# A change to a kernel

A Trainium2 kernel in raw Bass. Each change is traced through the code before it is run; then its result is given, and at the end why.

## The inputs

From the reference program:

~~~python
D_MODEL = 1024
BATCH = 1
SEQ = 256
DEPTH = 1
N_BRANCH = 4
BRANCH_W = D_MODEL // 4
HEAD_DIM = 64
POOL_WINDOWS = (2, 4, 8, 16)
POOL_GROUP = BRANCH_W // len(POOL_WINDOWS)
FOX_HEADS = BRANCH_W // HEAD_DIM
DSA_HEADS = BRANCH_W // HEAD_DIM
IDX_HEADS = 4
IDX_DIM = 64
DSA_TOPK = 256
CONV_W = 31
CONV_CH = BRANCH_W
N_GROUPS = 4
EXPERTS_PER_GROUP = 4
N_EXPERTS = N_GROUPS * EXPERTS_PER_GROUP
TOP_K_INNER = 2
D_FF_EXPERT = D_MODEL // 2
Q_BLOCK = 128
LN_EPS = 1e-5
NEG_INF = -1e30
DEEPNORM_ALPHA = (2.0 * DEPTH) ** 0.25
DEEPNORM_BETA = (8.0 * DEPTH) ** -0.25
SPLIT_SIZES = (
    BRANCH_W,
    FOX_HEADS * HEAD_DIM,
    FOX_HEADS * HEAD_DIM,
    FOX_HEADS * HEAD_DIM,
    FOX_HEADS,
    DSA_HEADS * HEAD_DIM,
    HEAD_DIM,
    HEAD_DIM,
    IDX_HEADS * IDX_DIM,
    IDX_DIM,
    IDX_HEADS,
    2 * CONV_CH,
    N_BRANCH * D_MODEL,
)
P_TOTAL = sum(SPLIT_SIZES)
kernel_name = "hybrid_pool_fox_dsa_conv_hmoe_deepnorm"
def setup_inputs(seed: int = 0) -> dict:
    key = jax.random.key(seed)
    ks = jax.random.split(key, 32)
    L, D = DEPTH, D_MODEL
    f32 = jnp.float32
    nrm = lambda k, shape, s: (jax.random.normal(k, shape, f32) * s)
    return {
        "x": nrm(ks[0], (BATCH, SEQ, D), 1.0),
        "ln_in_g": 1.0 + nrm(ks[1], (D,), 0.05),
        "ln_in_b": nrm(ks[2], (D,), 0.05),
        "w_in": nrm(ks[3], (L, D, P_TOTAL), D ** -0.5),
        "b_forget": 3.0 + nrm(ks[4], (L, FOX_HEADS), 0.5),
        "b_gate": nrm(ks[5], (L, N_BRANCH * D), 0.1),
        "pool_w": nrm(ks[6], (L, len(POOL_WINDOWS), POOL_GROUP, POOL_GROUP), POOL_GROUP ** -0.5),
        "pool_scale": 1.0 + nrm(ks[7], (L, BRANCH_W), 0.1),
        "conv_dw": nrm(ks[8], (L, CONV_W, CONV_CH), CONV_W ** -0.5),
        "conv_b": nrm(ks[9], (L, CONV_CH), 0.02),
        "conv_ln_g": 1.0 + nrm(ks[10], (L, CONV_CH), 0.05),
        "conv_ln_b": nrm(ks[11], (L, CONV_CH), 0.05),
        "w_branch": nrm(ks[12], (L, N_BRANCH, BRANCH_W, D), BRANCH_W ** -0.5),
        "w_out": nrm(ks[13], (L, D, D), D ** -0.5 * DEEPNORM_BETA),
        "ln1_g": 1.0 + nrm(ks[14], (L, D), 0.05),
        "ln1_b": nrm(ks[15], (L, D), 0.05),
        "router_g": nrm(ks[16], (L, D, N_GROUPS), D ** -0.5),
        "router_g_b": nrm(ks[17], (L, N_GROUPS), 0.01),
        "router_e": nrm(ks[18], (L, D, N_EXPERTS), D ** -0.5),
        "router_e_b": nrm(ks[19], (L, N_EXPERTS), 0.01),
        "expert_w_gate": nrm(ks[20], (L, N_EXPERTS, D, D_FF_EXPERT), D ** -0.5),
        "expert_w_up": nrm(ks[21], (L, N_EXPERTS, D, D_FF_EXPERT), D ** -0.5),
        "expert_w_down": nrm(ks[22], (L, N_EXPERTS, D_FF_EXPERT, D), D_FF_EXPERT ** -0.5 * DEEPNORM_BETA),
        "ln2_g": 1.0 + nrm(ks[23], (L, D), 0.05),
        "ln2_b": nrm(ks[24], (L, D), 0.05),
    }
def setup_inputs(seed=0):
    import zlib
    import numpy as np
    out = dict(_drawn_inputs(seed))
    spreads = {}
    factors = {'b_forget': 37.096,
     'b_gate': 3.403,
     'conv_b': 5.38,
     'conv_ln_g': 3.383,
     'conv_ln_b': 5.323,
     'router_g_b': 24.32,
     'router_e_b': 24.201}
    for name, (base, spread) in spreads.items():
        noise = np.random.default_rng([zlib.crc32(name.encode()), seed]).standard_normal(out[name].shape)
        drawn = base * np.exp(spread * noise) if base else spread * noise
        out[name] = __import__('jax').numpy.asarray(drawn.astype(out[name].dtype))
    for name, factor in factors.items():
        out[name] = (out[name] * factor).astype(out[name].dtype)
    return out
~~~

## The kernel

This version passes the check below. Parts that the changes do not touch are left out, as marked.

~~~python
import concourse.bass as bass
from concourse import mybir
from contextlib import ExitStack
def hybrid_trunk_kernel(nc: bass.Bass, a: dict, out: bass.AP):
    F32 = mybir.dt.float32
    I32 = mybir.dt.int32
    ALU = mybir.AluOpType
    ACT = mybir.ActivationFunctionType
    AX = mybir.AxisListType
    P = 128
    T, D = a["x"].shape[1], a["x"].shape[2]
    TB = T // P
    KC = D // P
    HALF = 512
# ... lines 15 to 24 left out
    DFF = a["expert_w_gate"].shape[3]
    FC = DFF // P
    PAIRS = NE // 2
    GROUPS = NE // 4
    BODY = 4
    CAP = 64
# ... lines 31 to 57 left out
    for name, src in (("ln_in_g", a["ln_in_g"].rearrange("(c p) -> c p", p=P)),
                      ("ln_in_b", a["ln_in_b"].rearrange("(c p) -> c p", p=P)),
                      ("conv_dw", a["conv_dw"][0].rearrange("w (c p) -> (w c) p", p=P)),
                      ("pool_scale", a["pool_scale"][0].rearrange("(c p) -> c p", p=P)),
                      ("conv_b", a["conv_b"][0].rearrange("(c p) -> c p", p=P)),
                      ("conv_ln_g", a["conv_ln_g"][0].rearrange("(c p) -> c p", p=P)),
# ... lines 64 to 72 left out
    with ctx:
        def sb(name, shape, dt=F32):
            return ctx.enter_context(nc.sbuf_tensor(name, shape, dt))
        def sem(name):
            return ctx.enter_context(nc.semaphore(name))
        SLOTS = 6
        RING = 8
# ... lines 80 to 87 left out
        def early(part, shape, rows=P):
# ... lines 89 to 116 left out
        slot_no = sb("slot_no", [P, CAP])
# ... lines 118 to 126 left out
        gx = sb("gx", [P, 2, KC])
# ... lines 128 to 160 left out
        xg = early(2, [KC, 2 * P])
# ... lines 162 to 165 left out
        yT = xg
# ... lines 167 to 170 left out
        wcur = rounded[RING][:, wcur_at:wcur_at + TB * 4].rearrange("p (t i e) -> p t i e", t=TB, i=2)
        wslot = early(2, [1])
        silu_g = early(2, [DFF])
        assert place[2] <= KC * HALF
        moe_r = rounded[RING + 1]
        moe_at = [0]
        def moe_rounded(n):
            moe_at[0] += n
            return moe_r[:, moe_at[0] - n:moe_at[0]]
        disp = moe_rounded(TB * 4 * CAP).rearrange("p (t e s) -> p t e s", t=TB, e=4)
        comb = moe_rounded(2 * TB * P).rearrange("p (i n) -> p i n", i=2)
        yhi = moe_rounded(D)
        ylo = moe_rounded(D)
        place[2] = KC * HALF + moe_at[0]
        hexp = early(2, [DFF])
        hexT = early(2, [FC * P])
        MERGED_IN = (2, 3, 0, 7)
        h1lo = rounded[RING + 2][:, 0:TB * D].rearrange("p (t n) -> p t n", t=TB)
        h1hi = rounded[RING + 2][:, TB * D:2 * TB * D].rearrange("p (t n) -> p t n", t=TB)
        def by_rows(t):
            return work[:, t, :].rearrange("p (j q i) -> p j i q", i=4, q=P)
        def part_rows(part, t):
            return part[:, t, :].rearrange("p (j i q) -> p j i q", i=4, q=P)
        npass_f = sb("npass_f", [P, 8])
        npass_i = sb("npass_i", [P, 2], I32)
        acc = hn
        bank = ctx.enter_context(nc.psum_tensor("bank", [P, 8, HALF], F32))
# ... lines 198 to 204 left out
        s_slot = [sem(f"slot{i}_loaded") for i in range(RING)]
# ... lines 206 to 281 left out
        s_lnA = sem("layer1_params_scaled")
        s_re = sem("router_exp_argument")
        s_rex = sem("router_exp_done")
        s_mask = sem("expert_mask_ready")
        s_rank = sem("ranks_in_psum")
        s_tot = sem("expert_totals_in_psum")
# ... lines 288 to 297 stand in the diff
        m_g0 = sem("expert_gate_first_chunks_used")
        m_g = sem("expert_gate_in_psum")
        m_u0 = sem("expert_up_first_chunks_used")
        m_u = sem("expert_up_in_psum")
        m_silu = sem("expert_silu_done")
        m_h = sem("expert_hidden_ready")
# ... lines 304 to 313 left out
        m_acc = sem("residual_sum_begun_or_added_to")
# ... lines 315 to 327 left out
        FIRST = [0] * RING
        LOADED, BEFORE, last_in = {}, {}, {}
        for name, (s, transfers) in FRONT.items():
            FIRST[s] += 16 * transfers
            LOADED[name] = FIRST[s]
            BEFORE[name] = last_in.get(s)
            last_in[s] = name
        def slot(name, cols=HALF):
            return ring[:, SLOT[name], 0:KC * cols].rearrange("p (k n) -> p k n", n=cols)
        def loaded(eng, name):
            eng.wait_ge(s_slot[SLOT[name]], LOADED[name])
        def rounded_slot(s):
            return rounded[s][:, :].rearrange("p (k n) -> p k n", n=HALF)
        hT_part = [rounded[0][:, i * KC * T:(i + 1) * KC * T].rearrange("p (k t) -> p k t", t=T)
                   for i in range(2)]
        WB_PART = [(1, SLOT["wb0"]), (RING + 3, SLOT["wb1"])]
        br_part = [rounded[RING + 2][:, i * KC * T:(i + 1) * KC * T].rearrange("p (n c t) -> p n c t", n=NB, c=2)
# ... lines 345 to 348 left out
        def merged_part(c, part):
            at = ((2 + part) * 4 + c % 4) * T
            return rounded[RING + c // 4][:, at:at + T]
        QUARTER = KC * HALF // 4
# ... lines 353 to 363 left out
        EXPERT_SLOT = (5, 6, 7, 2, 1, 3, 0, 4)
        def expert_slot(s):
            return ring[:, s, :].rearrange("p (e n) -> p e n", e=2)
        def expert_part(pair, part):
            e = slice(2 * pair, 2 * pair + 2)
            w, half = (e_down, part - 4) if part >= 4 else ((e_gate, e_up)[part % 2], part // 2)
            return w[:, e, half, :]
        PART_USED = (m_g0, m_u0, m_g, m_u, m_d0, m_y)
        def load_part(eng, n, halves=range(2)):
            s = EXPERT_SLOT[n % RING]
            src = expert_part(*divmod(n, 6))
            for e in halves:
                eng.dma_start(expert_slot(s)[:, e], src[:, e]).then_inc(s_slot[s], 8 * 2)
        @block.sync
        def _(sp):
# ... lines 379 to 382 left out
            sp.dma_start(d[:, :, 0:n], w_in[:, :, col["iq"]:col["iq"] + n]).then_inc(s_slot[0], 16)
            sp.dma_start(d[:, :, n:n + DH], w_in[:, :, col["dk"]:col["dk"] + DH]).then_inc(s_slot[0], 16)
            d = slot("s_dsa", DSAC)
            at = 0
            for name in ("dq", "dv", "iw", "ff"):
                n = sizes[name]
                sp.dma_start(d[:, :, at:at + n], w_in[:, :, col[name]:col[name] + n]).then_inc(s_slot[1], 16)
                at += n
            sp.dma_start(slot("s_fox"), w_in[:, :, col["fq"]:col["fq"] + 2 * BW]).then_inc(s_slot[2], 16)
            v = slot("s_val")
            sp.dma_start(v[:, :, 0:BW], w_in[:, :, col["pool"]:col["pool"] + BW]).then_inc(s_slot[3], 16)
            sp.dma_start(v[:, :, BW:2 * BW], w_in[:, :, col["fv"]:col["fv"] + BW]).then_inc(s_slot[3], 16)
            sp.dma_start(slot("s_conv"), w_in[:, :, col["conv"]:col["conv"] + 2 * BW])\
                .then_inc(s_slot[4], 16)
            for t in range(8):
# ... lines 398 to 400 left out
                sp.dma_start(slot(f"g{t}"), w_in[:, :, c:c + HALF]).then_inc(s_slot[SLOT[f"g{t}"]], 16)
            for dq in range(2):
                slot_free(sp, f"wb{dq}")
                sp.dma_start(slot(f"wb{dq}"), w_br[:, :, dq * HALF:(dq + 1) * HALF])\
                    .then_inc(s_slot[SLOT[f"wb{dq}"]], 16)
            for j in range(2):
                slot_free(sp, f"wo{j}")
                sp.dma_start(slot(f"wo{j}"), w_out[:, :, j * HALF:(j + 1) * HALF])\
                    .then_inc(s_slot[SLOT[f"wo{j}"]], 16)
# ... lines 410 to 424 left out
            def load_pairs(body, half, first):
                for n in range(first, BODY * 6):
                    before, bpart = divmod(n - RING + BODY * 6, 6)
                    sp.wait_ge(PART_USED[bpart], body * BODY + before - BODY + 1)
# ... lines 429 to 441 left out
            sp.dma_start(out_v[:, 0, 0:HALF], work[:, 0, 0:HALF]).then_inc(s_out, 16)
            sp.wait_ge(s_fin, 3)
            sp.dma_start(out_v[:, 1, 0:HALF], work[:, 1, 0:HALF]).then_inc(s_out, 16)
            sp.wait_ge(s_out, 16 * 4)
        @block.gpsimd
        def _(pool):
# ... lines 448 to 457 left out
            for r, src in vec_src[2:]:
                pool.dma_start(vrows[r:r + src.shape[0], :], src).then_inc(s_vr, 16)
# ... lines 460 to 473 left out
            link(pool.iota(disti[:, 0:CAP], [[1, CAP]], base=1, channel_multiplier=0))
            link(pool.tensor_copy(slot_no[:, :], disti[:, 0:CAP]))
# ... lines 476 to 479 left out
            def affine(t, dst, lnp, done):
                link(pool.tensor_tensor(dst[:, t, :], work[:, t, :], lnp[:, 0, :], ALU.mult))
                pool.tensor_tensor(dst[:, t, :], dst[:, t, :], lnp[:, 1, :], ALU.add).then_inc(done, 1)
# ... lines 483 to 490 left out
            for i, name in enumerate(("ln1_g", "ln1_b")):
                pool.dma_start(gx[:, i, :].rearrange("p (h i) -> p h i", h=2),
# ... lines 493 to 499 left out
            pool.memset(poolv[:, :, 0:PADP], 0.0)
            pool.memset(pooled[0][:, :, 0:PADP], 0.0)
            pool.memset(pooled[1][:, :, 0:PADP], 0.0).then_inc(s_ppad, 1)
            for name in ("s_val", "s_conv"):
                for q in range(4):
                    c = slice(q * QUARTER, (q + 1) * QUARTER)
# ... lines 506 to 521 stand in the diff
        @block.scalar
        def _(act):
            nln = [0]
            def root(t):
                nln[0] += 1
                act.wait_ge(s_var, nln[0])
                act.activation(mv[:, t, 3:4], mv[:, t, 2:3], ACT.Sqrt).then_inc(s_std, 1)
            def turned_rows(t):
                act.wait_ge(s_xT, 2 * t + 1)
                for k in range(KC // 2):
                    act.activation(hT[:, k, t * P:(t + 1) * P], bank[:, 5 * t, k * P:(k + 1) * P], ACT.Identity,
                                   bias=vcol[:, ROW["ln_in_b"] + k:ROW["ln_in_b"] + k + 1],
                                   scale=vcol[:, ROW["ln_in_g"] + k:ROW["ln_in_g"] + k + 1]).then_inc(s_hTa, 1)
            for r, src in vec_src[:2]:
                act.dma_start(vrows[r:r + src.shape[0], :], src).then_inc(s_vin, 16)
# ... lines 537 to 539 left out
            act.activation(work[:, 0, :], work[:, 0, :], ACT.Identity, bias=mv[:, 0, 5:6], scale=mv[:, 0, 4:5])\
# ... lines 541 to 561 left out
            for src, dst in ((slice(0, DH), ikT), (slice(DH, P), dkT)):
                for half in (slice(0, DH), slice(DH, P)):
                    last = act.activation(dst[half, :], u[src, 0, :], ACT.Copy)
# ... lines 565 to 581 left out
            act.activation(fs[:, 2], fs[:, 1], ACT.Exp, scale=-1.0).then_inc(s_lsa, 1)
            u = unit("dq")
            act.activation(dqT[:, :, :], u, ACT.Copy, scale=SCALE).then_inc(s_uout["dq"], 1)
# ... lines 585 to 599 left out
            act.activation(fqT[:, :, :], u, ACT.Copy, scale=SCALE).then_inc(s_uout["fq"], 1)
# ... lines 601 to 605 left out
            def exps(i):
# ... lines 607 to 609 left out
                for hh in range(NH):
                    last = act.activation(logit[b][:, hh, 0:n], logit[b][:, hh, 0:n], ACT.Exp,
                                          bias=smx[:, i // TB, b, 0, hh:hh + 1],
# ... lines 613 to 680 left out
            for q in range(2):
                r = slice(DH * q, DH * q + DH)
                for j in range(2):
                    c = ROW["pool_scale"] + j
                    last = act.activation(poolT[r, j, :], bank[r, 2 + q, j * T:(j + 1) * T],
                                          ACT.Copy, scale=vcol[r, c:c + 1])
# ... lines 687 to 706 left out
            for c in range(2):
                last = act.activation(convT[:, c, :], bank[:, 7, c * T:(c + 1) * T], ACT.Silu,
                                      bias=vcol[:, ROW["conv_ln_b"] + c:ROW["conv_ln_b"] + c + 1],
                                      scale=vcol[:, ROW["conv_ln_g"] + c:ROW["conv_ln_g"] + c + 1])
# ... lines 711 to 733 left out
            act.activation(lflat, lflat, ACT.Copy, scale=ALPHA).then_inc(s_lnA, 1)
# ... lines 735 to 739 left out
            def layer1(t, half):
                act.wait_ge(s_nmr, t + 1)
                act.wait_ge(s_yTo, 2 * t + 2)
                c = slice(half * HALF, (half + 1) * HALF)
                act.activation(work[:, t, c], work[:, t, c], ACT.Identity, bias=mv[:, t, 5:6], scale=mv[:, t, 4:5])\
                    .then_inc(s_z1, 1)
            def layer1_rounded(t, half):
                act.wait_ge(s_z1, 2 * t + half + 1)
                act.activation(part_rows(h1hi, t)[:, half], by_rows(t)[:, half], ACT.Copy).then_inc(s_h1hi, 1)
# ... lines 749 to 753 left out
            layer1(0, 1)
            layer1_rounded(0, 0)
            turned_out(1, 0)
            turned_out(1, 1)
            root(1)
            layer1(1, 0)
            layer1_rounded(1, 0)
# ... lines 761 to 775 stand in the diff
            npass = act.value_load(npass_i[0:1, 0:1], min_val=1, max_val=PASSES)
            with act.Fori(0, act.snap(npass * (PAIRS // BODY))) as body:
                for j in range(BODY):
                    it = body * BODY + j
# ... lines 780 to 786 stand in the diff
                    act.activation(hexT[:, :], bank[:, 4, :], ACT.Copy).then_inc(m_hTo, 1)
                    act.wait_ge(m_y0, it + 1)
                    act.activation(yhi[:, 0:HALF], bank[:, 5, :], ACT.Copy).then_inc(m_yhi, 1)
# ... lines 790 to 795 stand in the diff
            junk = xg[:, :, :].rearrange("p k s -> p (k s)")
            for i in range(4):
                half, t = divmod(i, 2)
                act.wait_ge(s_accd, i + 1)
                act.activation(junk[:, i * HALF:(i + 1) * HALF], acc[:, t, half * HALF:(half + 1) * HALF], ACT.Copy,
                               scale=-1.0 / D, accum_out=stats[:, t, half, 0:1]).then_inc(s_sum, 1)
            for t in range(TB):
                act.wait_ge(s_nm, t + 1)
                act.wait_ge(s_sum, 4)
                act.activation(junk[:, t * D:(t + 1) * D], acc[:, t, :], ACT.Square, bias=mv[:, t, 0:1],
                               accum_out=stats[:, t, 0, 1:2]).then_inc(s_var, 1)
                act.wait_ge(s_var, nln[0] + t + 1)
                act.activation(mv[:, t, 3:4], stats[:, t, 0, 1:2], ACT.Sqrt, bias=eps[:, :], scale=1.0 / D)\
                    .then_inc(s_std, 1)
            for t in range(TB):
                act.wait_ge(s_fin, 2 * t + 2)
                act.dma_start(out_v[:, t, HALF:D], work[:, t, HALF:D]).then_inc(s_out, 16)
        @block.tensor
        def _(pe):
# ... lines 815 to 821 left out
            def turn_rows(ready, apart, done):
                for t in range(TB):
                    pe.wait_ge(ready, t + 1)
                    for k in range(KC):
# ... lines 826 to 828 left out
                        if c == KC // 2 - 1:
                            last.then_inc(done, 1)
# ... lines 831 to 839 left out
            def by_channel(w, c0, width, first=False):
                o = start_unit()
                m = min(P, width)
                for c in range((width + P - 1) // P):
                    for i in range(KC):
                        k = i // 2 + KC // 2 * (i % 2)
                        if first and c == 0:
# ... lines 847 to 882 left out
            def scores(qT, kT, shared, b, done):
# ... lines 884 to 891 left out
                last.then_inc(done, 1)
# ... lines 893 to 1135 left out
            def gather(b):
                for k in (2 * b, 2 * b + 1):
                    for t in range(TB):
                        for part in (h1hi, h1lo):
                            last = pe.matmul(bank[:, 2 + b % 2, (k % 2) * 2 * P:(k % 2 + 1) * 2 * P],
                                             part[:, t, k * P:(k + 1) * P],
                                             disp[:, t].rearrange("p e s -> p (e s)"),
                                             start=(t == 0 and part is h1hi), stop=(t == TB - 1 and part is h1lo))
                last.then_inc(m_xg, 1)
            def merge(before, half):
                for t in range(TB):
                    for part in (yhi, ylo):
                        last = pe.matmul(bank[:, MERGED_IN[2 * half + t], :], comb[:, before % 2, t * P:(t + 1) * P],
# ... lines 1149 to 1180 stand in the diff
                                pe.transpose(bank[:, 7, t * P:(t + 1) * P], own[:, t].rearrange("p e s -> p (e s)"),
                                             ident[:, :])
                            for t in range(TB):
                                done = pe.matmul(bank[:, 7, TB * P:TB * P + 4],
                                                 disp[:, t, 2 * (j % 2):2 * (j % 2) + 2, :].rearrange("p e s -> p (e s)"),
# ... lines 1186 to 1203 stand in the diff
                    pe.wait_ge(m_h, it + 1)
                    hexp_rows = hexp[:, :].rearrange("p (j q i) -> p j i q", i=2, q=P)
                    for f in range(FC):
                        done = pe.transpose(bank[:, 4, f * P:(f + 1) * P], hexp_rows[:, f // 2, f % 2, :],
                                            ident[:, :])
                    done.then_inc(m_hT, 1)
                    pe.wait_ge(m_silu, it + 1)
# ... lines 1211 to 1217 stand in the diff
                                                 hexT[:, f * P + CAP * e:f * P + CAP * e + CAP],
                                                 w[:, e, f % 2 * D + half * HALF:f % 2 * D + (half + 1) * HALF],
                                                 start=(f == 0), stop=(f == FC - 1))
                        return done
                    pe.wait_ge(m_hTo, it + 1)
                    down(0, 0)
# ... lines 1224 to 1230 stand in the diff
                        else:
# ... lines 1232 to 1237 stand in the diff
                pairs_of_body(body, False)
# ... lines 1239 to 1246 stand in the diff
        @block.vector
        def _(dve):
            n = [0]
            def chain(ins):
                n[0] += 1
                ins.then_inc(s_dch, 1)
                return n[0]
# ... lines 1254 to 1256 left out
            def half_stats(t, src, i):
                link(dve.bn_stats(stats[:, t, i, :], src))
            def row_var(t, parts):
                link(dve.bn_aggr(mv[:, t, 0:2], stats[:, t, 0:parts, :]))
                dve.tensor_scalar(mv[:, t, 2:3], mv[:, t, 1:2], EPS, None, ALU.add).then_inc(s_var, 1)
            def row_stats(t, src, width):
                parts = (width + HALF - 1) // HALF
                for i in range(parts):
                    w = width // parts
                    last = dve.bn_stats(stats[:, t, i, :], src[:, i * w:(i + 1) * w])
# ... lines 1267 to 1272 left out
            def normalise(t, src, dst):
                return dve.tensor_scalar(dst, src, mv[:, t, 0:1], mv[:, t, 4:5], ALU.subtract, ALU.mult)
# ... lines 1275 to 1277 left out
            dve.scalar_tensor_tensor(out=mv[:, 0, 5:6], in0=mv[:, 0, 0:1], scalar=-1.0, in1=mv[:, 0, 4:5],
                                     op0=ALU.mult, op1=ALU.mult).then_inc(s_shift, 1)
# ... lines 1280 to 1286 left out
            for t in range(TB):
                dve.wait_ge(s_xT, 2 * t + 2)
                for k in range(KC // 2, KC):
                    c = k - KC // 2
                    dve.tensor_scalar(hT[:, k, t * P:(t + 1) * P], bank[:, 5 * t + 1, c * P:(c + 1) * P],
                                      vcol[:, ROW["ln_in_g"] + k:ROW["ln_in_g"] + k + 1],
                                      vcol[:, ROW["ln_in_b"] + k:ROW["ln_in_b"] + k + 1], ALU.mult, ALU.add)\
                        .then_inc(s_hTd, 1)
            dve.wait_ge(s_hThi, 1)
            dve.tensor_tensor(hT_part[1], hT[:, :, :], hT_part[0], ALU.subtract).then_inc(s_hTlo, 1)
            for q in range(4):
                c = slice(q * QUARTER, (q + 1) * QUARTER)
                dve.wait_ge(s_whi["s_fox"], q + 1)
                dve.tensor_tensor(rounded[SLOT["s_fox"]][:, c], ring[:, SLOT["s_fox"], c],
                                  rounded[ROUNDED_AT["s_fox"]][:, c], ALU.subtract)\
# ... lines 1302 to 1304 left out
            link(dve.tensor_tensor(fs[:, 0], misc[:, :, DH + NH:DH + 2 * NH],
                                   bforget[:, :].unsqueeze(1).broadcast_to([P, TB, NH]), ALU.add))
            link(dve.tensor_scalar(fs[:, 1], fs[:, 0], -1.0, None, ALU.mult))
            dve.tensor_tensor(fs[:, 1], fs[:, 0], fs[:, 1], ALU.max).then_inc(s_ls, 1)
            dve.wait_ge(s_lsa, 1)
            dve.tensor_scalar(fs[:, 3], fs[:, 2], 1.0, None, ALU.add).then_inc(s_ls, 1)
            def index_score(b):
                m = (b + 1) * P
                dve.wait_ge(s_rel, b + 1)
                for h in range(NH):
                    hh = 2 * (h % 2) + h // 2
                    w = misc[:, b, DH + h:DH + h + 1]
                    if h == 0:
                        ins = dve.tensor_scalar(score[b][:, :], rel[:, hh, 0:m], w, None, ALU.mult)
                    else:
                        ins = dve.scalar_tensor_tensor(out=score[b][:, :], in0=rel[:, hh, 0:m], scalar=w,
                                                       in1=score[b][:, :], op0=ALU.mult, op1=ALU.add)
# ... lines 1322 to 1332 left out
            def tile_rest(t):
                for q in range(4):
                    c = slice(q * QUARTER, (q + 1) * QUARTER)
                    dve.wait_ge(s_hi, 4 * t + q + 1)
                    dve.tensor_tensor(rounded[SLOT[f"g{t}"]][:, c], ring[:, SLOT[f"g{t}"], c],
                                      rounded[tile_part(t, 0)][:, c], ALU.subtract).then_inc(s_lo, 1)
# ... lines 1339 to 1341 left out
            dve.scalar_tensor_tensor(out=fs[:, 5], in0=fs[:, 0], scalar=0.0, in1=fs[:, 4],
                                     op0=ALU.min, op1=ALU.subtract).then_inc(s_lsb, 1)
# ... lines 1344 to 1355 left out
            dve.scalar_tensor_tensor(out=fbias1[:, :, :], in0=pair_bank(0), scalar=-1.0,
                                     in1=causal[:, :].unsqueeze(1).broadcast_to([P, NH, T]),
                                     op0=ALU.mult, op1=ALU.add).then_inc(s_cumo, 1)
# ... lines 1359 to 1395 left out
            done = [0, 0]
            def tap(taps):
                for j in taps:
                    for c in range(2):
                        w = vcol[:, ROW["conv_dw"] + 2 * j + c:ROW["conv_dw"] + 2 * j + c + 1]
                        src = hpad[:, c, j:j + T]
# ... lines 1402 to 1404 left out
                        else:
                            dve.wait_ge(s_dch, done[c])
# ... lines 1407 to 1412 left out
            def split_branch(n, src):
                dve.tensor_tensor(br_part[1][:, n], src, br_part[0][:, n], ALU.subtract).then_inc(s_brlo, 1)
# ... lines 1415 to 1425 left out
            dve.tensor_tensor(hpad[:, :, PADC:PADC + T], bank[:, 3, :].rearrange("p (c t) -> p c t", c=2),
                              glu[:, :, :], ALU.mult).then_inc(s_uout["conva"], 1)
# ... lines 1428 to 1449 left out
            src = poolv
            for g, w in enumerate(WINDOWS):
# ... lines 1452 to 1457 left out
                src = dst
# ... lines 1459 to 1471 left out
            dve.tensor_reduce(pick[:, :], ident[:, :].rearrange("p (q n) -> p n q", q=4)[:, 0:NG + NE, :], AX.X,
                              ALU.add).then_inc(s_rsum, 1)
# ... lines 1474 to 1487 left out
            def branch_weights_rest(dq, q):
                c = slice(q * QUARTER, (q + 1) * QUARTER)
                dve.wait_ge(s_wbhi, (NB - 1) * dq + q + 1)
                dve.tensor_tensor(rounded[SLOT[f"wb{dq}"]][:, c], ring[:, SLOT[f"wb{dq}"], c],
                                  rounded[WB_PART[dq][0]][:, c], ALU.subtract).then_inc(s_wblo[dq], 1)
# ... lines 1493 to 1500 left out
            def out_weights_rest(j, q):
                c = slice(q * QUARTER, (q + 1) * QUARTER)
                dve.wait_ge(s_wohi, 2 * q + j + 1)
                dve.tensor_tensor(rounded[SLOT[f"wo{j}"]][:, c], ring[:, SLOT[f"wo{j}"], c],
                                  rounded[WO_PART[j][0]][:, c], ALU.subtract).then_inc(s_wolo, 1)
# ... lines 1506 to 1509 left out
            for c in range(KC):
# ... lines 1511 to 1515 left out
                dve.tensor_tensor(g, bank[:, at:at + 2, :].rearrange("p a (n t) -> p (a n) t", n=2), g,
                                  ALU.mult).then_inc(s_mixp, 1)
# ... lines 1518 to 1521 left out
                dve.tensor_tensor(g[:, 0], g[:, 0], g[:, 1], ALU.add).then_inc(s_mix, 1)
# ... lines 1523 to 1531 left out
            def residual(t, j):
                dve.wait_ge(s_o, 2 * t + j + 1)
                c = slice(j * HALF, (j + 1) * HALF)
                dve.scalar_tensor_tensor(out=work[:, t, c], in0=hn[:, t, c], scalar=ALPHA,
                                         in1=bank[:, 4 + 2 * t + j, :], op0=ALU.mult, op1=ALU.add)\
                    .then_inc(s_y1, 1)
            def residual_stats(t, j):
                dve.wait_ge(s_y1, 2 * t + j + 1)
                half_stats(t, work[:, t, j * HALF:(j + 1) * HALF], j)
            def scale_and_shift(t):
                inverse_std(t)
                dve.scalar_tensor_tensor(out=mv[:, t, 5:6], in0=mv[:, t, 0:1], scalar=-1.0, in1=mv[:, t, 4:5],
                                         op0=ALU.mult, op1=ALU.mult).then_inc(s_nmr, 1)
# ... lines 1545 to 1562 left out
            for t in range(TB):
                dve.wait_ge(s_nmr, t + 1)
                link(dve.scalar_tensor_tensor(out=lgq[:, t, :], in0=rterm[:, 0, :], scalar=mv[:, t, 5:6],
                                              in1=rterm[:, 1, :], op0=ALU.mult, op1=ALU.add))
            def layer1_rest(t):
                dve.wait_ge(s_h1hi, TB + t + 1)
                dve.tensor_tensor(part_rows(h1lo, t)[:, 1], by_rows(t)[:, 1], part_rows(h1hi, t)[:, 1],
                                  ALU.subtract).then_inc(s_h1lo, 1)
            dve.wait_ge(s_rt, 1)
            for t in range(TB):
                last = dve.scalar_tensor_tensor(out=lg[:, t, :], in0=bank[:, 6, 32 * t:32 * t + NG + NE],
                                                scalar=mv[:, t, 4:5], in1=lgq[:, t, :], op0=ALU.mult, op1=ALU.add)
# ... lines 1575 to 1580 left out
            xflat_g = xg[:, :, :].rearrange("p k s -> p (k s)")
# ... lines 1582 to 1587 left out
            def of_groups(q):
                return q.rearrange("p (t r) j -> p t r j", t=TB)[:, :, 0, :].unsqueeze(3)\
                    .broadcast_to([P, TB, NG, EPG])
            link(dve.tensor_tensor(ahead, v1.unsqueeze(2).broadcast_to([P, rows, EPG, EPG]),
                                   v1.unsqueeze(3).broadcast_to([P, rows, EPG, EPG]), ALU.subtract))
            link(dve.scalar_tensor_tensor(out=beaten.rearrange("p r i j -> p r (i j)"),
                                          in0=ahead.rearrange("p r i j -> p r (i j)"), scalar=LARGE,
                                          in1=tie[:, :].unsqueeze(1).broadcast_to([P, rows, EPG * EPG]),
                                          op0=ALU.mult, op1=ALU.is_ge))
            link(dve.tensor_reduce(place_in, beaten, AX.X, ALU.add))
            dve.tensor_scalar(chosen, place_in, 1.5, None, ALU.is_lt)
            link(dve.tensor_scalar(hot1, place_in, 0.0, None, ALU.is_equal))
            mask4 = R[12].rearrange("p t (g j) -> p t g j", g=NG)
            hotg4 = of_groups(hot1)
            dve.tensor_tensor(mask4, hotg4, by_group(chosen), ALU.mult).then_inc(s_mask, 1)
            dve.tensor_scalar(hot2, place_in, 1.0, None, ALU.is_equal)
            dve.wait_ge(s_rank, 1)
            ranks = bank[:, 1, 0:2 * NE].rearrange("p (t g j) -> p t g j", t=TB, g=GROUPS)
            link(dve.tensor_tensor(rankp[:, 0:GROUPS].rearrange("p g t j -> p t g j"), ranks, mask4, ALU.mult))
            slots = slot_no[:, :].unsqueeze(1).broadcast_to([P, 4, CAP])
# ... lines 1608 to 1622 stand in the diff
            for q in range(1, PASSES):
                last = dve.tensor_scalar(npass_f[:, q:q + 1], npass_f[:, 6:7], CAP * q + 0.5, None, ALU.is_gt)
            link(last)
            link(dve.tensor_reduce(npass_f[:, PASSES:PASSES + 1], npass_f[:, 0:PASSES], AX.X, ALU.add))
            dve.tensor_copy(npass_i[:, 0:1], npass_f[:, PASSES:PASSES + 1]).then_inc(s_np, 1)
            dve.tensor_scalar(npass_i[:, 1:2], npass_f[:, PASSES:PASSES + 1], float(PAIRS // BODY), -1.0,
                              ALU.mult, ALU.add).then_inc(s_np, 1)
            dve.tensor_reduce(rv[:, 0, :], v1, AX.X, ALU.max)
            link(dve.scalar_tensor_tensor(out=v2, in0=hot1, scalar=TAKEN, in1=v1, op0=ALU.mult, op1=ALU.add))
            link(dve.tensor_reduce(rv[:, 1, :], v2, AX.X, ALU.max))
            top = rv[:, :, :].rearrange("p i (t r) -> p i t r", t=TB)
            dve.tensor_tensor(R[7][:, :, 0:NG], lg[:, :, 0:NG], top[:, 0, :, 0:1].broadcast_to([P, TB, NG]),
                              ALU.subtract)
            dve.tensor_tensor(R[7][:, :, NG:NG + NR], top[:, 1], top[:, 0], ALU.subtract).then_inc(s_re, 1)
# ... lines 1637 to 1640 left out
            link(dve.tensor_reduce(R[10][:, :, 0], R[8][:, :, 0:NG], AX.X, ALU.add))
            link(dve.tensor_scalar(R[10][:, :, 1:NR], e2, 1.0, None, ALU.add))
            link(dve.reciprocal(R[10][:, :, 0:NR], R[10][:, :, 0:NR]))
            link(dve.tensor_tensor(R[9][:, :, 0:NG], R[10][:, :, 1:NR],
                                   R[10][:, :, 0:1].broadcast_to([P, TB, NG]), ALU.mult))
            link(dve.tensor_tensor(R[9][:, :, NG:2 * NG], R[9][:, :, 0:NG], e2, ALU.mult))
            for hot, c in ((hot1, 0), (hot2, NG)):
                link(dve.tensor_tensor(by_group(hot), by_group(hot), R[9][:, :, c:c + NG].unsqueeze(3)
                                       .broadcast_to([P, TB, NG, EPG]), ALU.mult))
            link(dve.tensor_tensor(by_group(hot1), by_group(hot1), by_group(hot2), ALU.add))
            link(dve.tensor_tensor(R[13].rearrange("p t (g j) -> p t g j", g=NG), hotg4, by_group(hot1),
                                   ALU.mult))
# ... lines 1653 to 1658 left out
            pair_weights(0)
            dve.memset(rankp[:, PASSES * GROUPS], -1.0)
            dve.memset(wpair[:, PASSES * PAIRS], 0.0)
            for q in range(1, PASSES):
                dve.tensor_scalar(rankp[:, q * GROUPS:(q + 1) * GROUPS].rearrange("p g t j -> p (g t j)"),
                                  rankp[:, 0:GROUPS].rearrange("p g t j -> p (g t j)"), float(-CAP * q), None, ALU.add)
                last = pass_weights(q)
# ... lines 1666 to 1674 stand in the diff
                return dve.tensor_tensor(o, o, bank[:, MERGED_IN[i], :], ALU.add)
            dve.wait_ge(s_np, 1)
            npass = dve.value_load(npass_i[0:1, 0:1], min_val=1, max_val=PASSES)
            with dve.Fori(0, dve.snap(npass * (PAIRS // BODY))) as body:
                for j in range(BODY):
                    it = body * BODY + j
                    group = body * (BODY // 2) + j // 2
                    if j % 2 == 0:
                        dve.wait_ge(m_xg, group * 4 + 4)
                        gathered(3)
                    dve.wait_ge(m_cT, it + 1)
                    dve.tensor_copy(comb[:, j % 2, :], bank[:, 7, 0:TB * P])
                    for e in range(2):
                        r = slice(CAP * e, CAP * e + CAP)
                        last = dve.tensor_reduce(wslot[r, :], bank[r, 7, TB * P + e:TB * P + e + 3:2], AX.X, ALU.add)
                    last.then_inc(m_cTo, 1)
                    if j % 2:
                        dispatch(group + 1)
                    dve.wait_ge(m_cTo, it + 1)
                    dve.wait_ge(m_u, it + 1)
                    dve.wait_ge(m_silu, it + 1)
                    dve.scalar_tensor_tensor(out=hexp[:, :], in0=silu_g[:, :], scalar=wslot[:, 0:1],
                                             in1=bank[:, 1, :], op0=ALU.mult, op1=ALU.mult).then_inc(m_h, 1)
                    dve.wait_ge(m_acc, it * 4 + 2)
                    dve.wait_ge(s_acc, TB)
                    for i in range(4):
                        dve.wait_ge(m_c, it * 4 + i + 1)
                        merged(i).then_inc(m_acc, 1)
                    dve.wait_ge(m_wcur, it * 2 + 2)
                    pair_weights(it + 1)
                    for half in range(2):
                        dve.wait_ge(m_yhi, it * 2 + half + 1)
                        c = slice(half * HALF, (half + 1) * HALF)
                        dve.tensor_tensor(ylo[:, c], bank[:, 5 + half, :], yhi[:, c], ALU.subtract)\
                            .then_inc(m_ylo, 1)
                        if j % 2 and half == 0:
                            dve.wait_ge(m_xg, group * 4 + 6)
                            gathered(1)
            pairs = dve.snap(npass * PAIRS)
            dve.wait_ge(m_acc, pairs * 4 + 2)
            dve.wait_ge(s_lnp, 96)
            for i in range(4):
                dve.wait_ge(m_c, pairs * 4 + i + 1)
                merged(i).then_inc(s_accd, 1)
            def centred(t):
                dve.wait_ge(s_sum, TB + t + 1)
                dve.tensor_tensor(mv[:, t, 0:1], stats[:, t, 0, 0:1], stats[:, t, 1, 0:1], ALU.add).then_inc(s_nm, 1)
                dve.wait_ge(s_nm, t + 1)
                for c in (slice(0, HALF), slice(HALF, D)):
                    link(dve.scalar_tensor_tensor(out=work[:, t, c], in0=acc[:, t, c], scalar=mv[:, t, 0:1],
                                                  in1=ln1p[:, 0, c], op0=ALU.add, op1=ALU.mult))
            def scaled(t):
                inverse_std(t)
                for c in (slice(0, HALF), slice(HALF, D)):
                    dve.scalar_tensor_tensor(out=work[:, t, c], in0=work[:, t, c], scalar=mv[:, t, 4:5],
                                             in1=ln1p[:, 1, c], op0=ALU.mult, op1=ALU.add).then_inc(s_fin, 1)
# ... lines 1731 to 1755 left out
~~~

## The check

Each version is built for the chip and then run in the instruction-level simulator with its race detector on. The run must end, and the outputs must be finite and agree with the reference within bounds. A version can fail by a data race, a semaphore race, a deadlock, NaN or inf, wrong values, a read of memory that it has not written, or a refusal by the build. The simulator fills memory that was never written with NaN and refuses most reads of bytes that still belong to an earlier tile.

## Change 1, to the kernel above

~~~diff
--- before.py
+++ after.py
@@ -288,10 +288,12 @@
         s_tab = sem("tables_ready")
         s_np = sem("passes_known")
         s_h1hi = sem("layer1_output_rounded")
-        s_h1lo0 = sem("layer1_output_first_half_rest_rounded")
+        s_h1lo0 = sem("first_rows_first_half_rest_rounded")
+        s_h1lo1 = sem("second_rows_first_half_rest_rounded")
         s_h1lo = sem("layer1_output_second_half_rest_rounded")
         m_disp = sem("dispatch_ready")
         m_wcur = sem("pair_weights_copied")
+        m_x0 = sem("first_chunk_gathered_first_time")
         m_xg = sem("tokens_gathered")
         m_xga = sem("first_or_third_gathered_chunks_out")
         m_xgd = sem("second_or_fourth_gathered_chunks_out")
@@ -506,16 +508,15 @@
                     pool.wait_ge(s_whi[name], q + 1)
                     pool.tensor_tensor(rounded[SLOT[name]][:, c], ring[:, SLOT[name], c],
                                        rounded[ROUNDED_AT[name]][:, c], ALU.subtract).then_inc(s_wlo[name], 1)
-            for t in range(TB):
-                pool.wait_ge(s_h1hi, t + 1)
-                pool.tensor_tensor(part_rows(h1lo, t)[:, 0], by_rows(t)[:, 0], part_rows(h1hi, t)[:, 0],
-                                   ALU.subtract).then_inc(s_h1lo0, 1)
-            pool.wait_ge(m_disp, 1)
+            pool.wait_ge(s_h1hi, 1)
+            pool.tensor_tensor(part_rows(h1lo, 0)[:, 0], by_rows(0)[:, 0], part_rows(h1hi, 0)[:, 0],
+                               ALU.subtract).then_inc(s_h1lo0, 1)
+            pool.wait_ge(s_h1lo, TB)
             pool.memset(comb[:, 1, :].bitcast(F32), 0.0).then_inc(m_acc, 2)
             pool.memset(moe_r[:, moe_at[0] - 2 * D:moe_at[0]].bitcast(F32), 0.0).then_inc(m_ylo, 2)
             pool.wait_ge(s_lnA, 1)
             pool.wait_ge(m_wcur, 2)
-            pool.wait_ge(m_xgd, 2)
+            pool.wait_ge(m_xgd, 4)
             for t in range(TB):
                 pool.wait_ge(s_z1, 2 * t + 2)
                 affine(t, acc, ln1p, s_acc)
@@ -761,15 +762,16 @@
             layer1(1, 1)
             layer1_rounded(0, 1)
             layer1_rounded(1, 1)
-            def gathered(b):
-                for k in (2 * b, 2 * b + 1):
-                    last = act.activation(xg[:, k, :], bank[:, 2 + b % 2, (k % 2) * 2 * P:(k % 2 + 1) * 2 * P],
-                                          ACT.Identity, bias=gx[:, 1, k:k + 1], scale=gx[:, 0, k:k + 1])
-                return last
+            def gathered(k):
+                return act.activation(xg[:, k, :], bank[:, 2 + k // 2 % 2, (k % 2) * 2 * P:(k % 2 + 1) * 2 * P],
+                                      ACT.Identity, bias=gx[:, 1, k:k + 1], scale=gx[:, 0, k:k + 1])
+            act.wait_ge(m_x0, 1)
+            gathered(0).then_inc(m_xga, 1)
             act.wait_ge(m_xg, 1)
-            gathered(0).then_inc(m_xga, 1)
+            gathered(1).then_inc(m_xga, 1)
             act.wait_ge(m_xg, 2)
-            gathered(1).then_inc(m_xgd, 1)
+            gathered(2).then_inc(m_xgd, 1)
+            gathered(3).then_inc(m_xgd, 1)
             act.wait_ge(s_re, 1)
             act.activation(rt[:, 8, :, 0:2 * NG + 1], rt[:, 7, :, 0:2 * NG + 1], ACT.Exp).then_inc(s_rex, 1)
             act.wait_ge(s_np, 1)
@@ -780,7 +782,8 @@
                     group = body * (BODY // 2) + j // 2
                     if j % 2 == 0:
                         act.wait_ge(m_xg, group * 4 + 3)
-                        gathered(2).then_inc(m_xga, 1)
+                        gathered(4).then_inc(m_xga, 1)
+                        gathered(5).then_inc(m_xga, 1)
                     act.wait_ge(m_g, it + 1)
                     act.activation(silu_g[:, :], bank[:, 0, :], ACT.Silu).then_inc(m_silu, 1)
                     act.wait_ge(m_hT, it + 1)
@@ -790,6 +793,7 @@
                     if j % 2:
                         act.wait_ge(m_xg, group * 4 + 5)
                         gathered(0).then_inc(m_xga, 1)
+                        gathered(1).then_inc(m_xga, 1)
                     act.wait_ge(m_y, it + 1)
                     act.activation(yhi[:, HALF:D], bank[:, 6, :], ACT.Copy).then_inc(m_yhi, 1)
             act.activation(spare[:, :], ident[:, 0:1], ACT.Sqrt)
@@ -1149,32 +1153,56 @@
                                          part[:, half * HALF:(half + 1) * HALF], start=(part is yhi),
                                          stop=(part is ylo))
                     last.then_inc(m_c, 1)
-            pe.wait_ge(m_disp, 1)
-            pe.wait_ge(s_h1hi, TB)
-            pe.wait_ge(s_h1lo0, TB)
-            gather(0)
-            gather(1)
+            def gather_first():
+                for t in range(TB):
+                    for part, ready in ((h1hi, s_h1hi), (h1lo, (s_h1lo0, s_h1lo1)[t])):
+                        pe.wait_ge(m_disp, t + 1)
+                        pe.wait_ge(ready, t + 1 if part is h1hi else 1)
+                        for k in range(FC):
+                            done = pe.matmul(bank[:, 2 + k // 2, (k % 2) * 2 * P:(k % 2 + 1) * 2 * P],
+                                             part[:, t, k * P:(k + 1) * P],
+                                             disp[:, t].rearrange("p e s -> p (e s)"),
+                                             start=(t == 0 and part is h1hi and k % 2 == 0),
+                                             stop=(t == TB - 1 and part is h1lo and k % 2 == 1))
+                            if t == TB - 1 and part is h1lo:
+                                done.then_inc(m_xg if k % 2 else m_x0, 1)
+            def slot_weights(body, load):
+                s = EXPERT_SLOT[load % RING]
+                each = BODY * 6 // RING
+                pe.wait_ge(s_slot[s], body * (32 * each) + FIRST[s] + 32 * (load // RING + 1))
+                return expert_slot(s)
+            def expert_part_product(body, j, part):
+                group = body * (BODY // 2) + j // 2
+                h = part // 2
+                w = slot_weights(body, 6 * j + part)
+                for k in range(FC):
+                    if part % 2 == 0:
+                        pe.wait_ge((m_xga, m_xgd)[k // 2], group * 4 + 2 * h + k % 2 + 1)
+                    for e in range(2):
+                        c = P * (j % 2) + CAP * e
+                        done = pe.matmul(bank[CAP * e:CAP * e + CAP, part % 2, :], xg[:, FC * h + k, c:c + CAP],
+                                         w[:, e, k * HALF:(k + 1) * HALF],
+                                         start=(h == 0 and k == 0), stop=(h == 1 and k == FC - 1))
+                done.then_inc(PART_USED[part], 1)
+            gather_first()
+            pe.wait_ge(m_acc, 2)
+            expert_part_product(0, 0, 0)
             pe.wait_ge(s_np, 1)
             npass = pe.value_load(npass_i[0:1, 0:1], min_val=1, max_val=PASSES)
             def pairs_of_body(body, last):
                 for j in range(BODY):
                     it = body * BODY + j
                     group = body * (BODY // 2) + j // 2
-                    def weights(part):
-                        load = 6 * j + part
-                        s = EXPERT_SLOT[load % RING]
-                        each = BODY * 6 // RING
-                        pe.wait_ge(s_slot[s], body * (32 * each) + FIRST[s] + 32 * (load // RING + 1))
-                        return expert_slot(s)
                     own = disp[:, :, 2 * (j % 2):2 * (j % 2) + 2, :].bitcast(F32)
-                    pe.wait_ge(m_acc, it * 4 + 2)
-                    for part in range(4):
+                    if j:
+                        pe.wait_ge(m_acc, it * 4 + 2)
+                    for part in range(0 if j else 1, 4):
                         if part == 2:
                             if j % 2 == 0:
-                                pe.wait_ge(m_xga, group * 2 + 1)
+                                pe.wait_ge(m_xga, group * 4 + 2)
                                 pe.wait_ge(s_h1lo, TB)
                                 gather(2)
-                                pe.wait_ge(m_xgd, group * 2 + 1)
+                                pe.wait_ge(m_xgd, group * 4 + 2)
                                 gather(3)
                             pe.wait_ge(m_wcur, it * 2 + 2)
                             for t in range(TB):
@@ -1186,18 +1214,7 @@
                                                  wcur[:, t].rearrange("p i e -> p (i e)"),
                                                  start=(t == 0), stop=(t == TB - 1))
                             done.then_inc(m_cT, 1)
-                        h = part // 2
-                        w = weights(part)
-                        for k in range(FC):
-                            if part % 2 == 0 and k % 2 == 0:
-                                pe.wait_ge((m_xga, m_xgd)[k // 2], group * 2 + 1 + h)
-                            for e in range(2):
-                                c = P * (j % 2) + CAP * e
-                                done = pe.matmul(bank[CAP * e:CAP * e + CAP, part % 2, :],
-                                                 xg[:, FC * h + k, c:c + CAP],
-                                                 w[:, e, k * HALF:(k + 1) * HALF],
-                                                 start=(h == 0 and k == 0), stop=(h == 1 and k == FC - 1))
-                        done.then_inc(PART_USED[part], 1)
+                        expert_part_product(body, j, part)
                     pe.wait_ge(m_cTo, it + 1)
                     pe.wait_ge(m_ylo, it * 2 + 1)
                     merge(j + 1, 0)
@@ -1211,7 +1228,7 @@
                     pe.wait_ge(m_ylo, it * 2 + 2)
                     merge(j + 1, 1)
                     def down(half, part):
-                        w = weights(4 + part)
+                        w = slot_weights(body, 6 * j + 4 + part)
                         for f in (2 * part, 2 * part + 1):
                             for e in range(2):
                                 done = pe.matmul(bank[CAP * e:CAP * e + CAP, 5 + half, :],
@@ -1224,7 +1241,7 @@
                     down(1, 0).then_inc(m_d0, 1)
                     down(0, 1).then_inc(m_y0, 1)
                     if j % 2:
-                        pe.wait_ge(m_disp, group + 2)
+                        pe.wait_ge(m_disp, (group + 2) * TB)
                         pe.wait_ge(m_acc, it * 4 + 4)
                         if last and j == BODY - 1:
                             pe.transpose(bank[:, 2, 0:P], ident[:, :], ident[:, :]).then_inc(m_xg, 2)
@@ -1232,6 +1249,9 @@
                             gather(0)
                             gather(1)
                     down(1, 1).then_inc(m_y, 1)
+                if not last:
+                    pe.wait_ge(m_acc, (body + 1) * (4 * BODY) + 2)
+                    expert_part_product(body + 1, 0, 0)
             pe.wait_ge(s_np, 2)
             last_body = pe.value_load(npass_i[0:1, 1:2], min_val=1, max_val=PASSES * (PAIRS // BODY) - 1)
             with pe.Fori(0, last_body) as body:
@@ -1239,8 +1259,8 @@
             pairs_of_body(last_body, True)
             pairs = pe.snap(npass * PAIRS)
             pe.wait_ge(m_acc, pairs * 4 + 2)
-            pe.wait_ge(m_xga, pairs + 1)
-            pe.wait_ge(m_xgd, pairs + 1)
+            pe.wait_ge(m_xga, pairs * 2 + 2)
+            pe.wait_ge(m_xgd, pairs * 2 + 2)
             for half in range(2):
                 pe.wait_ge(m_ylo, pairs * 2 + half + 1)
                 merge(BODY + 1, half)
@@ -1608,15 +1628,17 @@
             def dispatch(group):
                 for t in range(TB):
                     r = rankp[:, bass.ds(group, 1), t, :].rearrange("p o e -> p (o e)")
-                    last = dve.tensor_tensor(disp[:, t], slots, r.unsqueeze(2).broadcast_to([P, 4, CAP]),
-                                             ALU.is_equal)
-                last.then_inc(m_disp, 1)
+                    dve.tensor_tensor(disp[:, t], slots, r.unsqueeze(2).broadcast_to([P, 4, CAP]),
+                                      ALU.is_equal).then_inc(m_disp, 1)
             def pair_weights(it):
                 w = wpair[:, bass.ds(it, 1), :, :].rearrange("p o t e -> p (o t) e")
                 dve.tensor_copy(wcur[:, :, 0, :], w).then_inc(m_wcur, 1)
                 dve.wait_ge(m_wcur, it * 2 + 1)
                 dve.tensor_tensor(wcur[:, :, 1, :], w, wcur[:, :, 0, :], ALU.subtract).then_inc(m_wcur, 1)
             dispatch(0)
+            dve.wait_ge(s_h1hi, 2)
+            dve.tensor_tensor(part_rows(h1lo, 1)[:, 0], by_rows(1)[:, 0], part_rows(h1hi, 1)[:, 0],
+                              ALU.subtract).then_inc(s_h1lo1, 1)
             dve.memset(npass_f[:, 0:1], 1.0)
             dve.wait_ge(s_tot, 1)
             link(dve.tensor_reduce(npass_f[:, 6:7], bank[:, 7, 0:NE], AX.X, ALU.max))
@@ -1666,9 +1688,9 @@
             link(last)
             def gathered(b):
                 for k in (2 * b, 2 * b + 1):
-                    last = dve.tensor_scalar(xg[:, k, :], bank[:, 3, (k % 2) * 2 * P:(k % 2 + 1) * 2 * P],
-                                             gx[:, 0, k:k + 1], gx[:, 1, k:k + 1], ALU.mult, ALU.add)
-                last.then_inc(m_xgd, 1)
+                    dve.tensor_scalar(xg[:, k, :], bank[:, 3, (k % 2) * 2 * P:(k % 2 + 1) * 2 * P],
+                                      gx[:, 0, k:k + 1], gx[:, 1, k:k + 1], ALU.mult, ALU.add)\
+                        .then_inc(m_xgd, 1)
             def merged(i):
                 half, t = divmod(i, 2)
                 o = acc[:, t, half * HALF:(half + 1) * HALF]
~~~

### Trace

1. The diff, in order.
- Semaphores: `s_h1lo1` and `m_x0` are new.
- Pool: it keeps only the t=0 half of the first `h1lo` subtraction. Its memsets of `comb[:,1]` and `yhi`/`ylo` now wait on `s_h1lo >= TB`. `m_xgd` wait goes 2 to 4.
- ACT: `gathered` works per chunk k, from banks 2 and 3, each chunk one increment of `m_xga` or `m_xgd`. The first chunk waits on `m_x0`.
- PE: `gather_first` replaces the first two gathers. `slot_weights` and `expert_part_product` are factored out. Part 0 of each body's first pair is hoisted.
- PE counts on `m_xga`, `m_xgd` and `m_disp` are rescaled, the final ones included.
- DVE: `dispatch` increments `m_disp` per t. DVE does the t=1 subtraction with `s_h1lo1`. DVE `gathered` increments per chunk.

2. Do the `m_xga` counts agree? Startup gives 2 (chunks 0, 1). Each group adds 2 for chunks 4, 5 and 2 for chunks 0, 1 of the next. The product waits for `group * 4 + 2 * h + k % 2 + 1`. Group 0, h=0: 1, 2. Group 0, h=1: 3, 4. Group 1, h=0: 5, 6. For 8 pairs the end value is 2 + 4*4 = 18, and `pairs * 2 + 2` is 18. The counts agree.

3. `m_xgd` has two incrementing engines. ACT gives 2 (chunks 2, 3), then DVE gives 2 (chunks 6, 7) after `m_xg >= 4`. PE issues `gather(3)` only after `m_xgd >= group * 4 + 2`, so DVE cannot increment before ACT's pair. Later groups come from DVE alone. Pool's wait for 4 means chunks 6, 7 of group 0 are out, as 2 meant before. No semaphore race there.

4. `m_disp`: `dispatch(0)` gives 2, each later dispatch 2. At group 0, j=1, PE waits for `(0 + 2) * 2` = 4, reached by `dispatch(1)`. In `gather_first` the waits are 1 and 2. `m_xg` becomes 1 at k=1 and 2 at k=3 of the last part; `gather(2)` then makes 3, `gather(3)` 4, so ACT's `group * 4 + 3` and DVE's `group * 4 + 4` still fit.

5. Who writes `h1lo` first halves? Pool does t=0 after `s_h1hi >= 1`. DVE does t=1 after `s_h1hi >= 2`. ACT's order is `layer1_rounded(0,0)`, `(1,0)`, `(0,1)`, `(1,1)`, so value 2 means t=1 half 0. PE waits `s_h1lo0` for t=0 and `s_h1lo1` for t=1. Each has one producer. Operands are SBUF, legal on both engines.

6. Can the moved Pool wait or the hoisted product deadlock? Pool's memsets need `s_h1lo` 2, from `layer1_rest`, which needs `s_h1hi` 3 and 4. ACT makes these before any `gathered`. The calls of `layer1_rest` are left out, but DVE's printed waits up to `s_np` are on `s_rank` and `s_tot`, and ACT's Exp, which follows the four startup `gathered`. Those need only `gather_first`, not the hoisted product. No cycle appears in the printed lines.

7. The hoist across bodies. At the end of body 0 PE waits `m_acc >= 1 * 16 + 2` = 18. DVE's merges give 2 + 4*4 = 18 after pair 3. Bank 0 (merge input 2) is then read out, and part 0 of body 1 may overwrite it. Weights: load 0 of body 1 is in slot 5, wait `96 + FIRST + 32`, the value used before. `PART_USED[0]` is still incremented once per pair: for a body's first pair in the prologue or at the end of the body before. The last body gets its part 0 from the end of the previous loop trip; `last_body` is at least 1, so that trip exists.

8. Accumulation bits in `gather_first`. Bank 2 holds k=0 in columns 0 to 255 and k=1 in 256 to 511; bank 3 holds k=2, 3. With t=0, `h1hi`, k=0 has `start` and clears the bits of the whole bank. k=1 has no `start`, finds its bits clear, and overwrites. Later matmuls add. The Trainium skill's PSUM page names this very idiom for groups on disjoint columns, so values are right. A `start` at k=1 would have lost k=0's sum, and it is absent.

9. What orders ACT's read of chunk 0? In the last part (t=1, `h1lo`) PE issues k=0, whose completion runs `done.then_inc(m_xg if k % 2 else m_x0, 1)`: `m_x0` becomes 1. PE then goes straight to k=1, which writes `bank[:, 2, 256:512]`, with no wait between. ACT has `act.wait_ge(m_x0, 1)` and then reads `bank[:, 2, 0:256]` in `gathered(0)`. Is there anything holding ACT until k=1 is complete? `m_xg >= 1` is waited on only after `gathered(0)`. Anything holding PE's k=1 until ACT has read? Its only waits are `m_disp` and `s_h1lo1`, met before k=0. So neither order holds.

10. The bytes are disjoint, but the bank is the same on all 128 partitions. The Trainium skill's PSUM page says that a TensorE write and a ScalarE read in one bank and quadrant at once raise a collision, even at disjoint columns, and that guards go by bank. The k=1 matmul streams 256 columns just as ACT begins. In the former code each `gather(b)` incremented `m_xg` only after both halves of a bank were written, and the other new reads (`gathered(1)` after `m_xg >= 1`, `gathered(2)` after `m_xg >= 2`) do the same.

11. Remaining bank-2 access: `gather(2)` waits for `m_xga >= group * 4 + 2`, so both ACT reads of bank 2 are out. `gather(3)` likewise has both reads of bank 3. In the loop each `gather(b)` increments only after both halves. These are closed.

12. Weighing: counts, first writers, accumulate bits and the hoisted product hold. The one open place is the first read of bank 2 released by `m_x0`, beside the unordered k=1 matmul into the same bank, met once on every run before the loop. Its detection rests on the race check treating a PSUM bank as the unit. The forecast is a PSUM bank conflict between PE and ACT.

Verdict before the run: it fails with a data race (chance of passing: 25 in 100).

### Result

The version failed with a data race.

~~~text
PsumBankConflict: PSUM bank conflict (core 0): Activation READ(bank) and the earlier PE WRITE(bank) both use PSUM bank 2, partitions 0-31, and nothing orders them: the earlier instruction is PE instruction #1593 and engine Activation is only synchronized with PE instructions through #1592.
Prior Instruction I-2809 :  PE Matmult out=[dt.float32@bank_set+1280:[[4096, 128], [1, 256]]] in=[dt.float32r@rounded9_set+256:[[4096, 128], [1, 256]], dt.float32r@rounded10_set+1152:[[4096, 128], [1, 128]]] start_tensor_calc=False stop_tensor_calc=True tile_size=(128, 128) tile_position=(0, 0)  update:S[tokens_gathered]++1
Current Instruction I-867 : ACT Activation wait:S[first_chunk_gathered_first_time]>=1 out=[dt.float32@gates_set+80:[[8192, 128], [1, 256]]] in=[dt.float32@bank_set+1024:[[4096, 128], [1, 256]], dt.float32@gx_set+8:[[16, 128], [1, 1]], dt.float32@gx_set:[[16, 128], [1, 1]], 0] func=ActivationFunctionType.Identity  update:S[first_or_third_gathered_chunks_out]++1
~~~

## Trying a fix

Steps 9 and 10 found it: PE #1593 (I-2809) is the k=1 matmul that increments `tokens_gathered`, while ACT I-867, released by `first_chunk_gathered_first_time`, knows PE only through #1592. ACT's first read of bank 2 must wait for the bank's last matmul, through `m_xg >= 1`.

~~~diff
--- before.py
+++ after.py
@@ -294,5 +294,4 @@
         m_disp = sem("dispatch_ready")
         m_wcur = sem("pair_weights_copied")
-        m_x0 = sem("first_chunk_gathered_first_time")
         m_xg = sem("tokens_gathered")
         m_xga = sem("first_or_third_gathered_chunks_out")
@@ -766,7 +765,6 @@
                 return act.activation(xg[:, k, :], bank[:, 2 + k // 2 % 2, (k % 2) * 2 * P:(k % 2 + 1) * 2 * P],
                                       ACT.Identity, bias=gx[:, 1, k:k + 1], scale=gx[:, 0, k:k + 1])
-            act.wait_ge(m_x0, 1)
+            act.wait_ge(m_xg, 1)
             gathered(0).then_inc(m_xga, 1)
-            act.wait_ge(m_xg, 1)
             gathered(1).then_inc(m_xga, 1)
             act.wait_ge(m_xg, 2)
@@ -1165,6 +1163,6 @@
                                              start=(t == 0 and part is h1hi and k % 2 == 0),
                                              stop=(t == TB - 1 and part is h1lo and k % 2 == 1))
-                            if t == TB - 1 and part is h1lo:
-                                done.then_inc(m_xg if k % 2 else m_x0, 1)
+                            if t == TB - 1 and part is h1lo and k % 2 == 1:
+                                done.then_inc(m_xg, 1)
             def slot_weights(body, load):
                 s = EXPERT_SLOT[load % RING]
~~~

ACT now reads bank 2 only after the k=1 matmul, the last startup write there, and PE next writes that bank after `m_xga >= 2`. `m_xg` still reaches 1 and 2, `m_xga` still gains one per chunk, and the removed semaphore has no other printed user. No wait cycle is added. The remaining risk is a fault hidden behind this one, in the moved Pool memsets or the product hoisted across bodies; both look ordered in the printed lines. Chance of passing: 86 in 100.

The patched version passed the check.

The patched version passed, though it was not run on a chip. The run confirms that it is enough for ACT's first read of bank 2 to follow the last of PE's eight startup matmuls there. The patch cures the fault and adds only that order. It gives up the `m_x0` signal, and with it the overlap of `gathered(0)` with the k = 1 matmul. The per-chunk counts, the split subtraction and the hoisted product stay; no run tested any of them alone.

## Why change 1 failed

The rule is one PSUM bank and quadrant at a time between engines, whatever the columns. It comes from the Trainium skill's PSUM page. A chip would be harmed where the two accesses overlap: the page measures `PSUM_COLLISION` and wrong read data for a TensorE write against a ScalarE read, disjoint columns included. In the kernel before the change, each `gather(b)` raised `m_xg` only after both halves of a bank were written.

The trace in hindsight. The forecast was right. Step 9 decided it by placing `m_x0` before the k = 1 matmul into bank 2, and step 10 supplied the bank rule.

Step 6 is false in its list: "DVE's printed waits up to `s_np` are on `s_rank` and `s_tot`, and ACT's Exp". The diff also prints `dve.wait_ge(s_h1hi, 2)` there, and no printed DVE line waits on `s_rex`. The conclusion stands, since ACT raises `s_h1hi` to 2 before its first gather. That step also rested on left-out lines for `layer1_rest`.

Step 12's doubt about the checker's unit is settled: the message names bank 2 and partitions 0-31, although the two accesses touch disjoint columns. The patched version leaves the hoisted product, the rescaled counts and the split subtraction as they were, so its pass supports those parts in the simulator.

To carry over. When a semaphore is moved earlier so that a reader can start on part of a PSUM bank, check whether the writing engine has an instruction into that bank and quadrant that is ordered neither before nor after the read. Disjoint columns do not separate a TensorE write from a ScalarE read.
